# A change to a kernel

A Trainium2 kernel in raw Bass. Each change is traced through the code before it is run; then its result is given, and at the end why.

## The inputs

From the reference program:

~~~python
D_MODEL = 1024
BATCH = 1
SEQ = 256
DEPTH = 2
MIX_W = D_MODEL // 4
N_BRANCH = 4
CHUNK = 64
EPS = 1e-6
ROPE_BASE = 10000.0
CONV_K = 4
RET_HEADS = 4
RET_DK = MIX_W // RET_HEADS
RET_DV = MIX_W // RET_HEADS
SSD_HEADS = 4
SSD_P = MIX_W // SSD_HEADS
SSD_N = 128
SSD_GROUPS = 2
SSD_CONV_CH = MIX_W + 2 * SSD_GROUPS * SSD_N
GLA_HEADS = 4
GLA_DK = MIX_W // (2 * GLA_HEADS)
GLA_DV = MIX_W // GLA_HEADS
GLA_RANK = 16
GLA_TAU = 16.0
ML_HEADS = 4
ML_DK = MIX_W // ML_HEADS
ML_DV = MIX_W // ML_HEADS
D_FF = 2816
N_EXPERTS = 8
TOP_K = 2
EXPERT_FF = 2816
IN_SIZES = (
    MIX_W, MIX_W, MIX_W, MIX_W,
    MIX_W, SSD_CONV_CH, SSD_HEADS,
    GLA_HEADS * GLA_DK, GLA_HEADS * GLA_DK, MIX_W, MIX_W, GLA_RANK,
    2 * MIX_W, MIX_W, MIX_W, ML_HEADS, ML_HEADS,
    N_BRANCH * D_MODEL,
)
IN_COLS = sum(IN_SIZES)
Q_BLOCK = 128
NEG_INF = -1e30
MLA_HEADS = 8
QK_NOPE = 64
QK_ROPE = 32
V_HEAD = 64
Q_LORA = 256
KV_LORA = 128
ROPE_THETA = 10000.0
POOL_GROUPS = 4
def setup_inputs(seed=0):
    out = dict(first_inputs(seed))
    for name, value in second_inputs(seed + 1).items():
        if name != "x":
            out[name + "_2"] = value
    return out
def setup_inputs(seed=0):
    import zlib
    import numpy as np
    out = dict(_drawn_inputs(seed))
    spreads = {}
    factors = {'ret_norm_g': 4.864,
     'gla_norm_g': 2.789,
     'ml_conv_b': 3.07,
     'ml_b_i': 64.0,
     'ml_norm_g': 8.0,
     'g_cq_2': 5.71,
     'g_ckv_2': 3.471}
    for name, (base, spread) in spreads.items():
        noise = np.random.default_rng([zlib.crc32(name.encode()), seed]).standard_normal(out[name].shape)
        drawn = base * np.exp(spread * noise) if base else spread * noise
        out[name] = jnp.asarray(drawn.astype(out[name].dtype))
    for name, factor in factors.items():
        out[name] = (out[name] * factor).astype(out[name].dtype)
    return out
~~~

## The kernel

This version passes the check below. Parts that the changes do not touch are left out, as marked.

~~~python
import numpy as np
from contextlib import ExitStack
import concourse.bass as bass
from concourse import mybir
F32 = mybir.dt.float32
F32R = mybir.dt.float32r
I32 = mybir.dt.int32
U32 = mybir.dt.uint32
ALU = mybir.AluOpType
ACT = mybir.ActivationFunctionType
AX = mybir.AxisListType
P = 128
T = 2
S = T * P
D = 1024
KD = D // P
EPS = 1e-6
NH = 4
MW = 256
NBR = 4
FF = 2816
FC = 256
NF = FF // FC
NE = 8
# ... lines 25 to 40 left out
NPIECE = 4
GU_PIECES, DN_PIECES = KD * 2 * FC // PIECE, 2 * D // PIECE
def pieces(c):
    return (GU_PIECES + DN_PIECES) * c - DN_PIECES * (c > 0)
ALL_PIECES = (GU_PIECES + DN_PIECES) * NF
# ... lines 46 to 57 left out
    sel = np.zeros((P, NH, P))
# ... lines 59 to 65 left out
    half = 32
# ... lines 67 to 77 left out
    off, at, cols = 0, {}, []
# ... lines 79 to 92 left out
    off, at, cols = 0, {}, []
# ... lines 94 to 126 left out
    gates = lambda b: [("gate", b, h, i) for h in range(2) for i in range(T)]
# ... lines 128 to 153 left out
        self.n, self.maker, self.of = 0, [], {}
# ... lines 155 to 170 left out
        self.index = {j: n for n, j in enumerate(jobs)}
    def filled(self, job):
        return self.fill0 + self.index[job] + 1
    def emptied(self, job):
        n = self.index[job]
        who = self.by[n]
        return who, (self.act0 if who == "act" else self.dve0) + self.by[:n + 1].count(who)
def build(nc, a, out):
# ... lines 179 to 184 left out
    with ctx:
        def sb(name, shape, dt=F32):
            return ctx.enter_context(nc.sbuf_tensor(name, shape, dt))
        def sem(name):
            return ctx.enter_context(nc.semaphore(name))
# ... lines 190 to 192 left out
            xn = xn_memory.enter_context(nc.sbuf_tensor("xn", [P, T, D], F32))
        low_rows = sb("low_rows", [P, 2, D], F32R)
        hT = sb("hT", [P, KD, S])
        hT_hi = sb("hT_hi", [P, KD, S], F32R)
        w_hi = sb("w_hi", [P, NPIECE, PIECE], F32R)
        w_lo = sb("w_lo", [P, NPIECE, PIECE], F32R)
        merged = sb("merged", [P, T, D])
        gates = sb("gates", [P, 2, T, D])
        u_z = sb("u_z", [P, T, MW])
        xs = sb("xs", [P, T, MW])
        scratch = sb("scratch", [P, 512])
# ... lines 204 to 207 left out
        small = sb("small", [P, 160])
# ... lines 209 to 215 left out
        with ExitStack() as mixers_memory:
            def mix(name, shape, dt=F32):
                return mixers_memory.enter_context(nc.sbuf_tensor(name, shape, dt))
# ... lines 219 to 229 left out
        fhT_hi = sb("fhT_hi", [P, 2, S], F32R)
        fhT_lo = sb("fhT_lo", [P, 2, S], F32R)
        xg_lo = sb("xg_lo", [P, KD, P], F32R)
        mrow_all = merged[:, 0, 0:2 * S].rearrange("p (k s) -> p k s", k=2)
        mrow = mrow_all[0:NH]
        def hT_lo(k):
            return low_rows[:, k % 2, (k // 2) * S:(k // 2 + 1) * S]
        def hT_lo_pair(q):
            return low_rows[:, :, q * S:(q + 1) * S]
# ... lines 239 to 241 left out
        ident, tri, ones, after = const("ident"), const("tri"), const("ones"), const("after")
# ... lines 243 to 253 left out
        gla_e, gla_k, gla_q = ch_in[:, 0:4], ch_in[:, 4:8], conv[:, 0:4]
# ... lines 255 to 260 stand in the diff
        em, den, rden = small[:, 44:52], small[:, 52:60], small[:, 60:68]
        negm = small[:, 68:76]
        r_tmp, r_in = small[:, 76:84], small[:, 84:86]
        g0 = gates[:, 0].rearrange("p t d -> p (t d)")
        router = g1[:, 0:64].rearrange("p (k e) -> p k e", k=KD)
        logit, one1, one2, both = (g1[:, 64 + 16 * n:80 + 16 * n].rearrange("p (t e) -> p t e", t=T) for n in range(4))
# ... lines 267 to 275 left out
        sel = g0[:, 4 * S:5 * S].rearrange("p (t s) -> p t s", t=T)
        selT = g0[:, 5 * S:6 * S]
        sel_tmp = g0[:, 6 * S:7 * S]
        xg_hi = hT_hi[:, :, 0:P]
# ... lines 280 to 311 left out
        pb = [ctx.enter_context(nc.psum_tensor(f"pb{n}", [P, 512], F32)) for n in range(4)]
        mb = [ctx.enter_context(nc.psum_tensor(f"mb{n}", [P, 512], F32)) for n in range(4)]
        filled, act_emptied, dve_emptied = sem("pb_filled"), sem("pb_act_emptied"), sem("pb_dve_emptied")
        arrived = [sem(f"w_arrived{n}") for n in range(NSLOT)]
        params_in, x_in, gain_in, ygain_in = sem("params_in"), [sem(f"x_in{i}") for i in range(T)], sem("gain_in"), sem("ygain_in")
# ... lines 317 to 322 stand in the diff
        pre_gain_in, ffn_gain_in = sem("pre_gain_in"), [sem(f"ffn_gain_in{k}") for k in range(2)]
        conv_raw, conv_ready = sem("conv_raw"), sem("conv_ready")
        alpha_mm, sp_abs, sp_exp, soft_ready = sem("alpha_mm"), sem("sp_abs"), sem("sp_exp"), sem("soft_ready")
        cums_mm, g_ready, e_ready, xs_mm, xdt_ready = (sem(s) for s in ("cums_mm", "g_ready", "e_ready", "xs_mm", "xdt_ready"))
# ... lines 327 to 333 left out
        gu_mm, silu_done, h_ready, ht_mm, ht_hi, ht_ready = (sem(s) for s in (
            "gu_mm", "silu_done", "h_ready", "ht_mm", "ht_hi", "ht_ready"))
        w_hi_ready, w_split, w_used, hT_split = (sem(s) for s in ("w_hi_ready", "w_split", "w_used", "hT_split"))
# ... lines 337 to 339 left out
        e_hi_ready, e_split, e_used, xg_hi_ready = (sem(s) for s in ("e_hi_ready", "e_split", "e_used", "xg_hi_ready"))
# ... lines 341 to 343 left out
        sel_ready, gather_mm, xg_ready, selT_ready, scatter_mm, ys_ready = (sem(s) for s in (
            "sel_ready", "gather_mm", "xg_ready", "selT_ready", "scatter_mm", "ys_ready"))
        e_arrived = [sem(f"e_arrived{n}") for n in range(NSLOT)]
        e_silu, e_h, e_ht_mm, e_ht_hi, e_ht = (sem(s) for s in ("e_silu", "e_h", "e_ht_mm", "e_ht_hi", "e_ht"))
        zero_ready, moe_mm, sel_step = sem("zero_ready"), sem("moe_mm"), sem("sel_step")
# ... lines 349 to 362 left out
        BK = []
        base = (0, 0, 0)
        for L in range(2):
            BK.append(Banks(bank_jobs1(), *base, 0))
            base = BK[-1].end
        for L in range(2):
            BK.append(Banks(bank_jobs2(), *base, 0))
            base = BK[-1].end
        PC = Pieces()
        MIX, FFN = [0] * 4, [0] * 3
        for L in range(4):
# ... lines 374 to 380 left out
        def low_done(m):
            return (w_split if PC.maker[m] == "dve" else pool_split), PC.nth(m)
        closing = {}
        n_used, used_at = 0, {}
        for key, m in PC.of.items():
# ... lines 386 to 391 left out
        def place_used(m):
            return (filled, closing[m]) if m in closing else (w_used, used_at[m])
# ... lines 394 to 444 left out
        for L in range(2):
# ... lines 446 to 567 left out
        def _(pool):
            def low_parts(lo, hi):
                for m in range(lo, hi):
                    pool.wait_ge(w_hi_ready, m + 1)
                    nc.gpsimd.tensor_tensor(w_lo[:, m % NPIECE], source[m][0], w_hi[:, m % NPIECE].bitcast(F32),
                                            ALU.subtract).then_inc(pool_split, 1)
# ... lines 574 to 589 left out
                off += n
# ... lines 591 to 597 stand in the diff
                if L:
# ... lines 599 to 605 left out
                low_parts(MIX[L], MIX[L] + 40)
# ... lines 607 to 613 stand in the diff
            for l in range(2):
                L, n = 2 + l, 5 + 4 * l
# ... lines 616 to 621 stand in the diff
# ... lines 622 to 637 left out
        def _(pe):
# ... lines 639 to 643 left out
            def open_bank(B, job):
                n = B.index[job]
                if n >= 4:
                    who, v = B.emptied(B.jobs[n - 4])
                    pe.wait_ge(act_emptied if who == "act" else dve_emptied, v)
                return pb[n % 4]
            def turn_jobs(B, first, src, ready):
                for k in range(4):
                    bank = open_bank(B, ("turn", first + k))
                    for i in range(T):
                        pe.wait_ge(*ready(i))
                    for kk in range(2):
                        for i in range(T):
# ... lines 657 to 662 stand in the diff
                if spec[0] == "ch":
                    for n, (col, m) in enumerate(spec[1]):
# ... lines 665 to 679 left out
            def acted(B, job):
                who, v = B.emptied(job)
                pe.wait_ge(act_emptied if who == "act" else dve_emptied, v)
            def split_product(o, a_hi, a_lo, n, cols, start, stop):
                hi, lo = w_hi[:, n % NPIECE, cols], w_lo[:, n % NPIECE, cols]
# ... lines 685 to 690 stand in the diff
                    m = PC.of[(L,) + key + (q,)]
                    if q == 0:
                        for i in range(T):
                            open_bank(B, key + (i,))
                    pe.wait_ge(*low_done(m))
                    for i in range(T):
                        it = slice(i * P, (i + 1) * P)
                        bank = pb[B.index[key + (i,)] % 4]
                        for kk in range(2):
                            k = 2 * q + kk
# ... lines 701 to 707 stand in the diff
# ... lines 708 to 864 left out
            def ffn(u):
                for c in range(NF + 1):
                    g = u * NF + c
                    if c:
                        for i in range(T):
                            pe.wait_ge(h_ready, T * g - T + i + 1)
                        for kk in range(2):
# ... lines 872 to 880 stand in the diff
                            pe.wait_ge(ht_ready, g)
                        m = FFN[u] + n
                        pe.wait_ge(*low_done(m))
                        for i in range(T):
# ... lines 885 to 892 left out
                            else:
# ... lines 894 to 900 stand in the diff
# ... lines 901 to 916 left out
# ... lines 917 to 937 stand in the diff
                                ins = turn(mb[3][:, kk * P:(kk + 1) * P], fh[:, 0, kk * P:(kk + 1) * P], ident)
# ... lines 939 to 947 left out
                        else:
                            kk = q - GU_PIECES
                            for h in range(2):
                                ins = split_product(mb[h][:], fhT_hi[:, kk, 0:P], fhT_lo[:, kk, 0:P], n,
# ... lines 952 to 968 stand in the diff
# ... lines 969 to 1115 left out
            for L in range(2):
# ... lines 1117 to 1128 left out
                    pe.wait_ge(perch_ready, 1)
# ... lines 1130 to 1143 stand in the diff
                B = BK[L]
                turn_jobs(B, 0, xn, lambda i: (xn_ready, T * n + i + 1))
                for k in range(4):
                    acted(B, ("turn", k))
# ... lines 1148 to 1158 stand in the diff
            f = nc.scalar.activation
            def square_sums(n, ready):
                if n:
                    act.wait_ge(xn_ready, T * n)
# ... lines 1163 to 1186 stand in the diff
                    job = ("proj", c, j)
                    bank = pb[B.index[job] % 4]
                    cp = lambda dst, src, fn=ACT.Copy, sc=1.0: (dst, src, fn, sc)
# ... lines 1190 to 1226 left out
            def high_to(m):
                high_parts(made[0], m)
                made[0] = m
# ... lines 1230 to 1335 left out
            def experts():
# ... lines 1337 to 1339 left out
                with act.Fori(0, n_pass) as t:
                    def high_parts(lo, hi):
                        for n in range(lo, hi):
# ... lines 1343 to 1345 left out
                            act.wait_ge(e_used, t * ALL_PIECES + place_free(n) + NPIECE)
# ... lines 1347 to 1356 stand in the diff
                            at = min(pieces(c) + 3, ALL_PIECES)
                            act.wait_ge(e_ht_mm, t * NF + c)
                            f(fhT_hi[:, :, 0:P], mb[3][:, 0:2 * P].rearrange("p (k s) -> p k s", k=2), ACT.Copy).then_inc(e_ht_hi, 1)
# ... lines 1360 to 1457 left out
            for L in range(2):
# ... lines 1459 to 1465 left out
                proj(L, 2)
# ... lines 1467 to 1497 stand in the diff
            chain = [0]
            def link(ins):
                chain[0] += 1
                ins.then_inc(dve_step, 1)
                v.wait_ge(dve_step, chain[0])
            def acted(B, job):
                v.wait_ge(act_emptied, B.emptied(job)[1])
            def rsqrt(r, m, done=None):
                t = r_tmp[:, 0:m.shape[1]]
                link(ts(r.bitcast(I32), m.bitcast(I32), 1, None, ALU.arith_shift_right))
                link(ts(r.bitcast(I32), r.bitcast(I32), -1.0, float(0x5F3759DF), ALU.mult, ALU.add))
                for step in range(3):
                    link(tt(t, r, r, ALU.mult))
                    link(stt(out=t, in0=t, scalar=-0.5, in1=m, op0=ALU.mult, op1=ALU.mult))
                    ins = stt(out=r, in0=t, scalar=1.5, in1=r, op0=ALU.add, op1=ALU.mult)
                    if step < 2 or done is None:
                        link(ins)
# ... lines 1515 to 1520 stand in the diff
                return place
            def norm(n, dst=xn):
                v.wait_ge(squares, T * (n + 1))
                link(ts(r_in, ssq, 1.0 / D, EPS, ALU.mult, ALU.add))
                rsqrt(rstd, r_in)
                g = gains_landed(n)
                for i in range(T):
                    stt(out=dst[:, i, :], in0=x[:, i, :], scalar=rstd[:, i:i + 1], in1=g, op0=ALU.mult,
                        op1=ALU.mult).then_inc(xn_ready, 1)
# ... lines 1530 to 1763 left out
            def rope(dst, src, c_, s_, n):
                for i in range(T):
# ... lines 1766 to 1771 left out
                    d = dst(i)
# ... lines 1773 to 1807 stand in the diff
# ... lines 1808 to 1844 left out
            def mixers2(l):
# ... lines 1846 to 1907 left out
# ... lines 1908 to 1923 stand in the diff
                for m in range(lo, hi):
                    v.wait_ge(w_hi_ready, m + 1)
                    low(w_lo[:, m % NPIECE], source[m][0], w_hi[:, m % NPIECE]).then_inc(w_split, 1)
            def low_parts(u, lo, hi):
                low_range(FFN[u] + lo, FFN[u] + hi)
# ... lines 1929 to 1932 left out
            def merged_low(L):
                B = BK[L]
                for q in range(4):
# ... lines 1936 to 1948 stand in the diff
                    g = u * NF + c
# ... lines 1950 to 1954 left out
                    if c < NF:
                        low_parts(u, at, pieces(c + 1) + 1)
                        at = pieces(c + 1) + 1
                        for i in range(T):
                            v.wait_ge(silu_done, T * g + i + 1)
                            if g:
# ... lines 1961 to 1971 stand in the diff
                        if h == 0:
                            link(ins)
# ... lines 1974 to 1980 stand in the diff
                wide = lambda col: col.unsqueeze(2).to_broadcast([P, T, NE])
# ... lines 1982 to 2029 left out
            def experts():
# ... lines 2031 to 2033 left out
                with v.Fori(0, n_pass) as t:
# ... lines 2035 to 2040 left out
                    def low_parts(lo, hi):
                        for m in range(lo, hi):
                            c, q = PIECE_LIST[m]
                            v.wait_ge(e_hi_ready, t * ALL_PIECES + m + 1)
# ... lines 2045 to 2056 stand in the diff
                    v.wait_ge(selT_ready, t + 1)
                    step(ts(slot_no, slot_no, float(P), None, ALU.add))
                    for c in range(NF + 1):
# ... lines 2060 to 2069 left out
                        if c == 0:
# ... lines 2071 to 2073 left out
                            select_places(step)
# ... lines 2075 to 2082 stand in the diff
                    v.wait_ge(rows_turned, 1)
                    cp(perch[:], mb[0][:, 0:P]).then_inc(perch_ready, 1)
                    v.wait_ge(perch_ready, 1)
# ... lines 2086 to 2112 stand in the diff
          "w_in_2", "g_pre_mix_2", "g_cq_2", "g_ckv_2", "w_uq_2", "w_ukv_2", "pool_w_2", "pool_scale_2", "g_sgu_v_2", "sgu_w_2",
# ... lines 2114 to 2128 left out
~~~

## The check

Each version is built for the chip and then run in the instruction-level simulator with its race detector on. The run must end, and the outputs must be finite and agree with the reference within bounds. A version can fail by a data race, a semaphore race, a deadlock, NaN or inf, wrong values, a read of memory that it has not written, or a refusal by the build. The simulator fills memory that was never written with NaN and refuses most reads of bytes that still belong to an earlier tile.

## Change 1, to the kernel above

~~~diff
--- before.py
+++ after.py
@@ -255,6 +255,7 @@
         fsg, fh = xs, u_z
         ret_qk = conv[:, 6:10]
         ssq, rstd, ssq_half = small[:, 0:2], small[:, 2:4], small[:, 136:140]
+        ssq_gained, rstd_out, m_out, h_out, t_out = (small[:, 140 + 2 * n:142 + 2 * n] for n in range(5))
         hs, hr = small[:, 4:12], small[:, 12:20]
         dA = small[:, 20:28]
         e_tok, nb_tok = small[:, 28:36], small[:, 36:44]
@@ -317,6 +318,7 @@
         stored = sem("stored")
         dve_step = sem("dve_step")
         squares, xn_ready = sem("squares"), sem("xn_ready")
+        half_ready, half_turned, tile_down = sem("half_ready"), sem("half_turned"), sem("tile_down")
         rows_turned, perch_ready, ea_ready = sem("rows_turned"), sem("perch_ready"), sem("ea_ready")
         x_ready = sem("x_ready")
         ident_in, tables_in, first_gain_in, rstd_ready = sem("ident_in"), sem("tables_in"), sem("first_gain_in"), sem("rstd_ready")
@@ -591,7 +593,9 @@
             pool.dma_start(alpha_w[:], a["gla_w_alpha"].rearrange("l r n -> r l n")).then_inc(params_in, 16)
             def load_gain(n, src):
                 place, landed, _, former = GAINS[n]
-                if former is not None:
+                if n == 6:
+                    pool.wait_ge(x_ready, 3 * T)
+                elif former is not None:
                     pool.wait_ge(xn_ready, T * (former + 1))
                 pool.dma_start(place, src.partition_broadcast(P)).then_inc(landed, 16)
             for L in range(2):
@@ -607,7 +611,8 @@
             pool.wait_ge(merged_ready, 2)
             pool.dma_start(router, a["router_w"][0].rearrange("(k p) e -> p k e", p=P)).then_inc(router_in, 16)
             load_gain(4, a["final_norm_g"])
-            pool.wait_ge(filled, BK[1].filled(("turn", 7)))
+            pool.wait_ge(filled, BK[1].filled(("turn", 11)))
+            pool.wait_ge(xn_ready, T * 4)
             load_gain(5, a["g_pre_mix_2"][0])
             pool.wait_ge(gla_put, 10)
             pool.dma_start(cst2, cdram2[:, :]).then_inc(cst2_in, 16)
@@ -616,6 +621,7 @@
                 if l:
                     load_gain(n, a["g_pre_mix_2"][l])
                 load_gain(n + 1, a["g_post_mix_2"][l])
+                pool.wait_ge(xn_ready, T * (n + 1))
                 low_parts(MIX[L], MIX[L] + 4)
                 pool.wait_ge(merged_ready, 2 + l)
                 for lo, w, name in ((0, MW, "g_cq_2"), (MW, P, "g_ckv_2"), (MW + P, MW, "g_sgu_v_2")):
@@ -657,6 +663,16 @@
                             ins = turn(bank[:, kk * S + i * P:kk * S + (i + 1) * P],
                                        src[:, i, (2 * k + kk) * P:(2 * k + kk + 1) * P], ident)
                     ins.then_inc(filled, 1)
+            def turn_half(L, half):
+                B = BK[L]
+                for k in (2 * half, 2 * half + 1):
+                    bank = open_bank(B, ("turn", 8 + k))
+                    pe.wait_ge(half_ready, 4 * L + 2 * half + T)
+                    for kk in range(2):
+                        for i in range(T):
+                            ins = turn(bank[:, kk * S + i * P:kk * S + (i + 1) * P],
+                                       merged[:, i, (2 * k + kk) * P:(2 * k + kk + 1) * P], ident)
+                    ins.then_inc(half_turned if half == 0 else filled, 1)
             def proj_job(B, job, w, chunk_lo, width, spec):
                 bank = open_bank(B, job)
                 wv = w[:, 0:KD * width].rearrange("p (k n) -> p k n", k=KD)
@@ -685,6 +701,23 @@
                 mm(o, a_hi, hi, start=start, stop=False)
                 mm(o, a_lo, hi, start=False, stop=False)
                 return mm(o, a_hi, lo, start=False, stop=stop)
+            def split_by_tile(L, key):
+                B = BK[L]
+                for i in range(T):
+                    it = slice(i * P, (i + 1) * P)
+                    bank = open_bank(B, key + (i,))
+                    for q in range(4):
+                        m = PC.of[(L,) + key + (q,)]
+                        if i == 0:
+                            pe.wait_ge(*low_done(m))
+                        for kk in range(2):
+                            k = 2 * q + kk
+                            ins = split_product(bank[:], hT_hi[:, k, it], hT_lo(k)[:, it], m, slice(kk * 512, (kk + 1) * 512),
+                                                k == 0, k == KD - 1)
+                        if q == 3:
+                            ins.then_inc(filled, 1)
+                        elif i == T - 1:
+                            ins.then_inc(w_used, 1)
             def split_jobs(L, key, qs):
                 B = BK[L]
                 for q in qs:
@@ -701,7 +734,7 @@
                             ins = split_product(bank[:], hT_hi[:, k, it], hT_lo(k)[:, it], m, slice(kk * 512, (kk + 1) * 512),
                                                 k == 0, k == KD - 1)
                         if q == 3:
-                            ins.then_inc(filled, 1)
+                            ins.then_inc(filled, 3 if L < 2 and key == ("wout", 1) and i == T - 1 else 1)
                     if q < 3:
                         ins.then_inc(w_used, 1)
             def chunk(L, c):
@@ -872,9 +905,27 @@
                             for i in range(T):
                                 ins = turn(mb[2][:, kk * S + i * P:kk * S + (i + 1) * P], fh[:, i, kk * P:(kk + 1) * P], ident)
                         ins.then_inc(ht_mm, 1)
+                    if c == NF:
+                        pe.wait_ge(ht_ready, g)
+                        for i in range(T):
+                            it = slice(i * P, (i + 1) * P)
+                            for kk in range(2):
+                                m = FFN[u] + pieces(NF) + kk
+                                if i == 0:
+                                    pe.wait_ge(*low_done(m))
+                                for h in range(2):
+                                    ins = split_product(pb[2 * i + h][:], fhT_hi[:, kk, it], fhT_lo[:, kk, it], m,
+                                                        slice(h * 512, (h + 1) * 512), False, kk == 1)
+                                if i == T - 1:
+                                    ins.then_inc(w_used, 1)
+                                elif kk == 1:
+                                    ins.then_inc(tile_down, 1)
+                        continue
                     for n, (pc, q) in enumerate(PIECE_LIST):
                         if pc != c:
                             continue
+                        if u == 0 and c == 0 and q == 1:
+                            turn_half(0, 1)
                         if c == 0:
                             pe.wait_ge(hT_split, 4 * u + q + 1)
                         if q == GU_PIECES:
@@ -894,7 +945,7 @@
                                 kk = q - GU_PIECES
                                 for h in range(2):
                                     ins = split_product(pb[2 * i + h][:], fhT_hi[:, kk, it], fhT_lo[:, kk, it], m,
-                                                        slice(h * 512, (h + 1) * 512), c == 1 and kk == 0, c == NF and kk == 1)
+                                                        slice(h * 512, (h + 1) * 512), c == 1 and kk == 0, False)
                         ins.then_inc(w_used, 1)
             def experts():
                 pe.wait_ge(router_in, 16)
@@ -917,21 +968,24 @@
                 for n in range(4):
                     ins = mm(pb[n][:], ident, scratch[:], start=True, stop=False, skip_group_check=True)
                     if n == 2:
-                        ins.then_inc(scatter_mm, 1)
+                        ins.then_inc(scatter_mm, T)
                     if n == 3:
                         ins.then_inc(e_used, NPIECE)
-                def gather():
-                    for k in range(KD):
+                def gather(half):
+                    for k in range(4 * half, 4 * half + 4):
                         for i in range(T):
-                            ins = mm(mb[3 - k // 4][:, (k % 4) * P:(k % 4 + 1) * P], xn[:, i, k * P:(k + 1) * P], sel[:, i],
+                            ins = mm(mb[2 + half][:, (k % 4) * P:(k % 4 + 1) * P], xn[:, i, k * P:(k + 1) * P], sel[:, i],
                                      start=i == 0, stop=i == T - 1)
                     ins.then_inc(gather_mm, 1)
                 pe.wait_ge(sel_ready, 1)
-                gather()
+                gather(0)
+                gather(1)
                 n_pass = passes(pe)
                 with pe.Fori(0, n_pass) as t:
-                    pe.wait_ge(xg_ready, t + 1)
+                    pe.wait_ge(xg_ready, 2 * t + 1)
                     for n, (c, q) in enumerate(PIECE_LIST):
+                        if (c, q) == (0, 2):
+                            pe.wait_ge(xg_ready, 2 * t + 2)
                         if c and n == pieces(c):
                             pe.wait_ge(e_h, t * NF + c)
                             for kk in range(2):
@@ -952,17 +1006,16 @@
                                                     slice(h * 512, (h + 1) * 512), c == 1 and kk == 0, c == NF and kk == 1)
                         ins.then_inc(e_used, 1)
                     pe.wait_ge(sel_ready, t + 2)
-                    gather()
+                    gather(0)
                     pe.wait_ge(ys_ready, 2 * t + 2)
                     pe.wait_ge(selT_ready, t + 1)
                     for i in range(T):
                         for h in range(2):
                             ins = mm(pb[2 * i + h][:], selT[:, i * P:(i + 1) * P], ys[:, h * 512:(h + 1) * 512], start=False,
-                                     stop=False, skip_group_check=True)
-                    ins.then_inc(scatter_mm, 1)
-                for n in range(4):
-                    ins = mm(pb[n][:], ident, scratch[:], start=False, stop=True, skip_group_check=True)
-                ins.then_inc(moe_mm, 1)
+                                     stop=True, skip_group_check=True)
+                        ins.then_inc(scatter_mm, 1)
+                    gather(1)
+                mm(mb[0][:, 0:1], ident, scratch[:, 0:1], start=True, stop=True).then_inc(moe_mm, 1)
             def gate2(L, b, *ns):
                 for n in ns:
                     gate(L, b, n // 2, n % 2)
@@ -1130,14 +1183,16 @@
                 mixers(L)
                 turn_jobs(B, 4, merged, lambda i: (merged_ready, L + 1))
                 acted(B, ("turn", 7))
-                for h in range(2):
-                    split_jobs(L, ("wout", h), range(4))
-                turn_jobs(B, 8, xn, lambda i: (xn_ready, 4 * L + 2 + i + 1))
-                for k in range(4):
-                    acted(B, ("turn", 8 + k))
+                split_jobs(L, ("wout", 0), range(4))
+                split_jobs(L, ("wout", 1), range(2))
+                turn_half(L, 0)
+                split_jobs(L, ("wout", 1), range(2, 4))
                 if L == 0:
                     ffn(0)
                 else:
+                    turn_half(L, 1)
+                    for k in range(4):
+                        acted(B, ("turn", 8 + k))
                     experts()
             for l in range(2):
                 L, n = 2 + l, 5 + 4 * l
@@ -1148,11 +1203,16 @@
                 mixers2(l)
                 turn_jobs(B, 4, merged, lambda i: (merged_ready, L + 1))
                 acted(B, ("turn", 7))
-                for h in range(2):
-                    split_jobs(L, ("wout", h), range(4))
-                turn_jobs(B, 8, xn, lambda i: (xn_ready, T * (n + 2) + i + 1))
+                split_jobs(L, ("wout", 0), range(4))
+                split_by_tile(L, ("wout", 1))
                 for k in range(4):
-                    acted(B, ("turn", 8 + k))
+                    bank = open_bank(B, ("turn", 8 + k))
+                    pe.wait_ge(half_ready, 4 * L + T + k // 2 + 1)
+                    for kk in range(2):
+                        for i in range(T):
+                            ins = turn(bank[:, kk * S + i * P:kk * S + (i + 1) * P],
+                                       merged[:, i, (2 * k + kk) * P:(2 * k + kk + 1) * P], ident)
+                    ins.then_inc(filled, 1)
                 ffn(1 + l)
         @block.scalar
         def _(act):
@@ -1163,24 +1223,31 @@
                 for i in range(T):
                     act.wait_ge(*ready(i))
                     f(gates[:, 0, i, :], x[:, i, :], ACT.Square, accum_out=ssq[:, i:i + 1]).then_inc(squares, 1)
-            def bank_squares(n, bank):
+            def bank_square(h, i, bank, ready):
+                act.wait_ge(*ready)
+                ins = f(gates[:, 0, i, h * 512:(h + 1) * 512], bank[:], ACT.Square, accum_out=ssq_half[:, 2 * h + i:2 * h + i + 1])
+                if h:
+                    ins.then_inc(squares, 1)
+            def down_squares(n, u):
                 act.wait_ge(xn_ready, T * n)
-                for h in range(2):
-                    for i in range(T):
-                        src, ready = bank(h, i)
-                        act.wait_ge(*ready)
-                        ins = f(gates[:, 0, i, h * 512:(h + 1) * 512], src[:], ACT.Square, accum_out=ssq_half[:, 2 * h + i:2 * h + i + 1])
-                        if h:
-                            ins.then_inc(squares, 1)
+                for i in range(T):
+                    for h in range(2):
+                        bank_square(h, i, pb[2 * i + h], (tile_down, u + 1) if i == 0 else place_used(FFN[u] + ALL_PIECES - 1))
             def empty(B, job, *moves):
                 act.wait_ge(filled, B.filled(job))
                 for dst, src, fn, sc in moves:
                     ins = f(dst, src, fn, scale=sc)
                 ins.then_inc(act_emptied, 1)
-            def turned(B, first, dst=hT):
-                for k in range(4):
+            def turned(B, first, dst=hT, ks=range(4)):
+                for k in ks:
                     bank = pb[B.index[("turn", first + k)] % 4]
                     empty(B, ("turn", first + k), (dst[:, 2 * k:2 * k + 2, :].rearrange("p k s -> p (k s)"), bank[:], ACT.Copy, 1.0))
+            def turned_early(L, dst):
+                B = BK[L]
+                for k in range(2):
+                    bank = pb[B.index[("turn", 8 + k)] % 4]
+                    act.wait_ge(half_turned, 2 * L + k + 1)
+                    f(dst[:, 2 * k:2 * k + 2, :].rearrange("p k s -> p (k s)"), bank[:], ACT.Copy).then_inc(act_emptied, 1)
             def proj(L, c):
                 B = BK[L]
                 for j, spec in enumerate(CHUNKS1[c][2]):
@@ -1347,10 +1414,9 @@
                             f(w_hi[:, n % NPIECE], expert_piece(c, q), ACT.Copy).then_inc(e_hi_ready, 1)
                     high_parts(0, 3)
                     at = 3
-                    act.wait_ge(gather_mm, t + 1)
                     for n in range(2):
-                        ins = f(xg_hi[:, 4 * n:4 * n + 4], mb[3 - n][:].rearrange("p (k s) -> p k s", k=4), ACT.Copy)
-                    ins.then_inc(xg_hi_ready, 1)
+                        act.wait_ge(gather_mm, 2 * t + n + 1)
+                        f(xg_hi[:, 4 * n:4 * n + 4], mb[2 + n][:].rearrange("p (k s) -> p k s", k=4), ACT.Copy).then_inc(xg_hi_ready, 1)
                     for c in range(NF + 1):
                         if c:
                             high_parts(at, min(pieces(c) + 3, ALL_PIECES))
@@ -1467,31 +1533,46 @@
                 mixers(L)
                 merged_turned(L)
                 high_to(MIX[L] + 48)
+                added = lambda i: (dve_emptied, BK[L].emptied(("wout", 1, i))[1])
                 if L == 0:
                     high_to(FFN[0] + 2)
-                square_sums(2 * L + 1, lambda i: (dve_emptied, BK[L].emptied(("wout", 1, i))[1]))
-                turned(BK[L], 8, hT_hi if L == 0 else hT)
-                if L == 0:
+                    turned_early(L, hT_hi)
                     high_to(FFN[0] + NPIECE)
+                    turned(BK[L], 8, hT_hi, (2, 3))
+                    square_sums(1, added)
                     ffn(0)
                 else:
+                    turned_early(L, hT)
+                    square_sums(3, added)
+                    turned(BK[L], 8, hT, (2, 3))
                     experts()
+                    act.wait_ge(moe_mm, 1)
                     square_sums(4, lambda i: (x_ready, T + i + 1))
+                    for i in range(T):
+                        act.wait_ge(xn_ready, T * 4 + i + 1)
+                        f(gates[:, 1, i, :], xn[:, i, :], ACT.Square, accum_out=ssq_gained[:, i:i + 1]).then_inc(squares, 1)
             for l in range(2):
                 L, n = 2 + l, 5 + 4 * l
-                square_sums(n, lambda i: (xn_ready, T * (n - 1) + i + 1))
+                if l:
+                    square_sums(n, lambda i: (xn_ready, T * (n - 1) + i + 1))
                 high_to(MIX[L] + 4)
                 turned(BK[L], 0)
                 hT_high(L)
                 mixers2(l)
                 merged_turned(L)
                 high_to(MIX[L] + 44)
-                bank_squares(n + 1, lambda h, i: (pb[BK[L].index[("wout", h, i)] % 4], (filled, BK[L].filled(("wout", h, i)))))
+                out = lambda h, i: (h, i, pb[BK[L].index[("wout", h, i)] % 4], (filled, BK[L].filled(("wout", h, i))))
+                act.wait_ge(xn_ready, T * (n + 1))
+                bank_square(*out(0, 0))
+                bank_square(*out(0, 1))
+                bank_square(*out(1, 0))
+                high_to(FFN[1 + l] + 3)
+                bank_square(*out(1, 1))
                 high_to(FFN[1 + l] + NPIECE)
+                turned(BK[L], 8, hT_hi)
                 square_sums(n + 2, lambda i: (xn_ready, T * (n + 1) + i + 1))
-                turned(BK[L], 8, hT_hi)
                 ffn(1 + l)
-                bank_squares(n + 3, lambda h, i: (pb[2 * i + h], place_used(FFN[1 + l] + ALL_PIECES - 1)))
+                down_squares(n + 3, 1 + l)
         @block.vector
         def _(v):
             tt, ts, stt, cp = nc.vector.tensor_tensor, nc.vector.tensor_scalar, nc.vector.scalar_tensor_tensor, nc.vector.tensor_copy
@@ -1515,6 +1596,16 @@
                     else:
                         ins.then_inc(done[0], 1)
                         v.wait_ge(*done)
+            def factor(i):
+                r, t, hm, m = (col[:, i:i + 1] for col in (rstd_out, t_out, h_out, m_out))
+                link(tt(m, ssq_half[:, i:i + 1], ssq_half[:, 2 + i:3 + i], ALU.add))
+                link(ts(hm, m, -0.5 / D, -0.5 * EPS, ALU.mult, ALU.add))
+                link(ts(m, m, 1.0 / D, EPS, ALU.mult, ALU.add))
+                link(ts(r.bitcast(I32), m.bitcast(I32), 1, None, ALU.arith_shift_right))
+                link(ts(r.bitcast(I32), r.bitcast(I32), -1.0, float(0x5F3759DF), ALU.mult, ALU.add))
+                for step in range(3):
+                    link(stt(out=t, in0=r, scalar=r, in1=hm, op0=ALU.mult, op1=ALU.mult))
+                    link(stt(out=r, in0=t, scalar=1.5, in1=r, op0=ALU.add, op1=ALU.mult))
             def gains_landed(n):
                 place, landed, count, _ = GAINS[n]
                 v.wait_ge(landed, count)
@@ -1773,35 +1864,73 @@
                     tt(d[:, :, 0], pc[:, :, 0], ps_[:, :, 1], ALU.subtract)
                     ins = tt(d[:, :, 1], pc[:, :, 1], ps_[:, :, 0], ALU.add)
                 return ins
-            def scale_by_gain(n):
-                if n:
-                    v.wait_ge(xn_ready, T * n)
-                g = gains_landed(n)
-                for i in range(T):
-                    tt(xn[:, i, :], x[:, i, :], g, ALU.mult).then_inc(xn_ready, 1)
             def row_factors(n, u):
                 v.wait_ge(squares, T * (n + 1))
                 link(ts(r_in, ssq, 1.0 / D, EPS, ALU.mult, ALU.add))
                 rsqrt(rstd, r_in, (rstd_ready, u + 1))
-            def post_norm(n, bank, B=None):
+            def post_mixers(n, L):
+                B = BK[L]
+                g, g_next = gains_landed(n), gains_landed(n + 1)
+                cols = [slice(h * 512, (h + 1) * 512) for h in range(2)]
+                def gained(h, i):
+                    v.wait_ge(filled, B.filled(("wout", h, i)))
+                    link(tt(merged[:, i, cols[h]], pb[B.index[("wout", h, i)] % 4][:], g[:, cols[h]], ALU.mult))
+                gained(0, 0)
+                gained(0, 1)
+                for i in range(T):
+                    gained(1, i)
+                    v.wait_ge(squares, T * n + i + 1)
+                    factor(i)
+                    for h in range(2):
+                        xv = x[:, i, cols[h]]
+                        ins = stt(out=xv, in0=merged[:, i, cols[h]], scalar=rstd_out[:, i:i + 1], in1=xv, op0=ALU.mult, op1=ALU.add)
+                        if i:
+                            ins.then_inc(dve_emptied, 2)
+                            v.wait_ge(dve_emptied, B.emptied(("wout", h, 1))[1])
+                        else:
+                            link(ins)
+                        tt(merged[:, i, cols[h]], xv, g_next[:, cols[h]], ALU.mult).then_inc(half_ready, 1)
+                    v.wait_ge(half_ready, 4 * L + 2 * i + 2)
+                    ts(t_out[:, i:i + 1], rstd_out[:, i:i + 1], 1.0, None, ALU.mult).then_inc(xn_ready, 1)
+                v.wait_ge(xn_ready, T * (n + 1))
+                ts(t_out, rstd_out, 1.0, None, ALU.mult).then_inc(xn_ready, T)
+            def post_ffn(n, u):
+                g = gains_landed(n)
+                for i in range(T):
+                    v.wait_ge(*((tile_down, u + 1) if i == 0 else place_used(FFN[u] + ALL_PIECES - 1)))
+                    for h in range(2):
+                        cs = slice(h * 512, (h + 1) * 512)
+                        link(tt(merged[:, i, cs], pb[2 * i + h][:], g[:, cs], ALU.mult))
                 v.wait_ge(squares, T * (n + 1))
                 link(tt(ssq, ssq_half[:, 0:2], ssq_half[:, 2:4], ALU.add))
                 link(ts(r_in, ssq, 1.0 / D, EPS, ALU.mult, ALU.add))
                 rsqrt(rstd, r_in)
-                g = gains_landed(n)
-                for h in range(2):
-                    for i in range(T):
-                        cs = slice(h * 512, (h + 1) * 512)
-                        ins = stt(out=xn[:, i, cs], in0=bank(h, i)[:], scalar=rstd[:, i:i + 1], in1=g[:, cs], op0=ALU.mult,
-                                  op1=ALU.mult)
-                        if B is None:
-                            link(ins)
-                        else:
-                            ins.then_inc(dve_emptied, 1)
-                        if h:
-                            if B is not None:
-                                v.wait_ge(dve_emptied, B.emptied(("wout", 1, i))[1])
-                            tt(x[:, i], x[:, i], xn[:, i], ALU.add).then_inc(xn_ready, 1)
+                for i in range(T):
+                    stt(out=x[:, i], in0=merged[:, i], scalar=rstd[:, i:i + 1], in1=x[:, i], op0=ALU.mult,
+                        op1=ALU.add).then_inc(xn_ready, 1)
+            def final_and_first():
+                v.wait_ge(moe_mm, 1)
+                g, g_next = gains_landed(4), gains_landed(5)
+                v.wait_ge(x_ready, 2 * T)
+                for i in range(T):
+                    tt(xn[:, i, :], x[:, i, :], g, ALU.mult).then_inc(xn_ready, 1)
+                v.wait_ge(xn_ready, 5 * T)
+                v.wait_ge(squares, 5 * T)
+                link(ts(r_in, ssq, 1.0 / D, EPS, ALU.mult, ALU.add))
+                rsqrt(rstd, r_in)
+                link(tt(r_in, rstd, rstd, ALU.mult))
+                v.wait_ge(squares, 6 * T)
+                link(tt(r_in, r_in, ssq_gained, ALU.mult))
+                link(ts(r_in, r_in, 1.0 / D, EPS, ALU.mult, ALU.add))
+                rsqrt(rstd_out, r_in)
+                link(tt(rstd_out, rstd_out, rstd, ALU.mult))
+                for i in range(T):
+                    stt(out=xn[:, i, :], in0=xn[:, i, :], scalar=rstd_out[:, i:i + 1], in1=g_next, op0=ALU.mult,
+                        op1=ALU.mult).then_inc(xn_ready, 1)
+                for i in range(T):
+                    stt(out=x[:, i, :], in0=x[:, i, :], scalar=rstd[:, i:i + 1], in1=g, op0=ALU.mult,
+                        op1=ALU.mult).then_inc(x_ready, 1)
+                v.wait_ge(x_ready, 3 * T)
             def merge2(L, b):
                 B = BK[L]
                 for h in range(2):
@@ -1908,16 +2037,18 @@
                 take_att(l, 1)
                 low_range(MIX[L] + 36, MIX[L] + 40)
                 merge2(L, 3)
-            def add_out(L):
+            def add_out(L, h):
                 B = BK[L]
-                for h in range(2):
-                    for i in range(T):
-                        job = ("wout", h, i)
-                        v.wait_ge(filled, B.filled(job))
-                        xv = x[:, i, h * 512:(h + 1) * 512]
-                        ins = tt(xv, xv, pb[B.index[job] % 4][:], ALU.add)
-                        ins.then_inc(dve_emptied, 1)
-                v.wait_ge(dve_emptied, B.emptied(("wout", 1, 1))[1])
+                cs = slice(h * 512, (h + 1) * 512)
+                for i in range(T):
+                    job = ("wout", h, i)
+                    v.wait_ge(filled, B.filled(job))
+                    tt(x[:, i, cs], x[:, i, cs], pb[B.index[job] % 4][:], ALU.add).then_inc(dve_emptied, 1)
+                v.wait_ge(dve_emptied, B.emptied(("wout", h, 1))[1])
+                g = gains_landed(2 * L + 1)
+                for i in range(T):
+                    tt(merged[:, i, cs], x[:, i, cs], g[:, cs], ALU.mult).then_inc(half_ready, 1)
+                v.wait_ge(half_ready, 4 * L + 2 * h + T)
             def low(dst, src, hi):
                 return tt(dst, src, hi.bitcast(F32), ALU.subtract)
             def low_range(lo, hi):
@@ -1936,13 +2067,22 @@
                     v.wait_ge(mT_hi_ready, 4 * L + q + 1)
                     low(hT_lo_pair(q), pb[B.index[("turn", 4 + q)] % 4][:].rearrange("p (k s) -> p k s", k=2),
                         hT_hi[:, 2 * q:2 * q + 2]).then_inc(dve_emptied, 1)
+            def low_turned(L, u, k):
+                B = BK[L]
+                acted(B, ("turn", 8 + k))
+                low(hT_lo_pair(k), pb[B.index[("turn", 8 + k)] % 4][:].rearrange("p (k s) -> p k s", k=2),
+                    hT_hi[:, 2 * k:2 * k + 2]).then_inc(hT_split, 1)
             def ffn(u):
-                B = BK[(0, 2, 3)[u]]
-                for k in range(4):
-                    job = ("turn", 8 + k)
-                    acted(B, job)
-                    low(hT_lo_pair(k), pb[B.index[job] % 4][:].rearrange("p (k s) -> p k s", k=2),
-                        hT_hi[:, 2 * k:2 * k + 2]).then_inc(hT_split, 1)
+                L = (0, 2, 3)[u]
+                if u == 0:
+                    low_parts(u, 2, 3)
+                    low_turned(L, u, 2)
+                    low_turned(L, u, 3)
+                    low_parts(u, 3, NPIECE)
+                else:
+                    for k in range(4):
+                        low_parts(u, k, k + 1)
+                        low_turned(L, u, k)
                 row_factors((1, 7, 11)[u], u)
                 at = NPIECE
                 for c in range(NF + 1):
@@ -1961,11 +2101,11 @@
                                 v.wait_ge(ht_mm, g)
                             stt(out=fh[:, i, :], in0=mb[i][:, FC:2 * FC], scalar=rstd[:, i:i + 1], in1=fsg[:, i, :], op0=ALU.mult,
                                 op1=ALU.mult).then_inc(h_ready, 1)
-                v.wait_ge(*place_used(FFN[u] + ALL_PIECES - 1))
                 if u == 0:
-                    add_banks()
-            def add_banks():
-                for i in range(T):
+                    add_banks(lambda i: v.wait_ge(*((tile_down, 1) if i == 0 else place_used(FFN[0] + ALL_PIECES - 1))))
+            def add_banks(ready):
+                for i in range(T):
+                    ready(i)
                     for h in range(2):
                         xv = x[:, i, h * 512:(h + 1) * 512]
                         ins = tt(xv, xv, pb[2 * i + h][:], ALU.add)
@@ -1974,7 +2114,7 @@
                     ins.then_inc(x_ready, 1)
             def route():
                 v.wait_ge(logits_mm, 1)
-                link(cp(logit.rearrange("p t e -> p (t e)"), mb[0][:, 0:2 * NE]))
+                link(tt(logit, mb[0][:, 0:2 * NE].rearrange("p (t e) -> p t e", t=T), rstd.unsqueeze(2).to_broadcast([P, T, NE]), ALU.mult))
                 cp(slot_no, const("iotap")).then_inc(e_split, ALL_PIECES)
                 v.wait_ge(e_split, ALL_PIECES)
                 rk = const("rank8").unsqueeze(1).to_broadcast([P, T, NE])
@@ -2045,12 +2185,11 @@
                             low(w_lo[:, m % NPIECE], expert_piece(c, q), w_hi[:, m % NPIECE]).then_inc(e_split, 1)
                     low_parts(0, 3)
                     at = 3
-                    v.wait_ge(xg_hi_ready, t + 1)
                     for half in range(2):
-                        ins = low(xg_lo[:, 4 * half:4 * half + 4], mb[3 - half][:].rearrange("p (k s) -> p k s", k=4),
-                                  xg_hi[:, 4 * half:4 * half + 4])
-                    ins.then_inc(xg_ready, 1)
-                    v.wait_ge(scatter_mm, t + 1)
+                        v.wait_ge(xg_hi_ready, 2 * t + half + 1)
+                        low(xg_lo[:, 4 * half:4 * half + 4], mb[2 + half][:].rearrange("p (k s) -> p k s", k=4),
+                            xg_hi[:, 4 * half:4 * half + 4]).then_inc(xg_ready, 1)
+                    v.wait_ge(scatter_mm, 2 * t + 2)
                     step(stt(out=selT, in0=quad_b[:, 0], scalar=slot_no, in1=quad_b[:, 2], op0=ALU.is_equal, op1=ALU.mult))
                     step(stt(out=sel_tmp, in0=quad_b[:, 1], scalar=slot_no, in1=quad_b[:, 3], op0=ALU.is_equal, op1=ALU.mult))
                     tt(selT, selT, sel_tmp, ALU.add).then_inc(selT_ready, 1)
@@ -2075,8 +2214,7 @@
                     v.wait_ge(e_used, t * ALL_PIECES + ALL_PIECES + NPIECE)
                     cp(ys[:, 512:1024], mb[1][:]).then_inc(ys_ready, 1)
                 assert n[0] == 7, n[0]
-                v.wait_ge(moe_mm, 1)
-                add_banks()
+                add_banks(lambda i: v.wait_ge(scatter_mm, n_pass * T + (1 + i)))
             for L in range(2):
                 norm(2 * L)
                 if L == 0:
@@ -2086,27 +2224,34 @@
                 mixers(L)
                 merged_low(L)
                 low_range(MIX[L] + 44, MIX[L] + 48)
-                add_out(L)
+                add_out(L, 0)
                 if L == 0:
-                    scale_by_gain(1)
-                    low_parts(0, 0, NPIECE)
+                    low_parts(0, 0, 1)
+                    low_turned(0, 0, 0)
+                    low_turned(0, 0, 1)
+                    low_parts(0, 1, 2)
+                    add_out(0, 1)
+                    ts(t_out, rstd, 1.0, None, ALU.mult).then_inc(xn_ready, T)
                     ffn(0)
                 else:
-                    norm(3)
+                    add_out(1, 1)
+                    v.wait_ge(squares, T * 4)
+                    link(ts(r_in, ssq, 1.0 / D, EPS, ALU.mult, ALU.add))
+                    rsqrt(rstd, r_in)
+                    for i in range(T):
+                        ts(xn[:, i, :], merged[:, i, :], rstd[:, i:i + 1], None, ALU.mult).then_inc(xn_ready, 1)
                     experts()
-            norm(4, x)
-            v.wait_ge(xn_ready, T * 5)
+            final_and_first()
             for l in range(2):
                 L, n = 2 + l, 5 + 4 * l
-                norm(n)
+                if l:
+                    norm(n)
                 mixers2(l)
                 merged_low(L)
                 low_range(MIX[L] + 40, MIX[L] + 44)
-                post_norm(n + 1, lambda h, i: pb[BK[L].index[("wout", h, i)] % 4], BK[L])
-                scale_by_gain(n + 2)
-                low_parts(1 + l, 0, NPIECE)
+                post_mixers(n + 1, L)
                 ffn(1 + l)
-                post_norm(n + 3, lambda h, i: pb[2 * i + h])
+                post_ffn(n + 3, 1 + l)
 INPUTS = ["x", "mix_norm_g", "w_in", "ret_norm_g", "ssd_conv_w", "ssd_conv_b", "ssd_dt_bias", "ssd_a_log", "ssd_d", "ssd_norm_g",
           "gla_w_alpha", "gla_b_alpha", "gla_norm_g", "ml_conv_w", "ml_conv_b", "ml_b_i", "ml_b_f", "ml_norm_g", "w_branch", "w_out",
           "ffn_norm_g", "ffn_w1", "ffn_w3", "ffn_w2", "router_w", "moe_w1", "moe_w3", "moe_w2", "final_norm_g",
~~~

### Trace

1. Hunks in order.
- `small[:, 140:150]` gets five new column pairs.
- New semaphores `half_ready`, `half_turned`, `tile_down`.
- Pool: gain 6 waits `x_ready` 3T; gain 5 waits turn 11 and `xn_ready` 8; a wait precedes the Pool `low_parts`.
- PE: `turn_half` and `split_by_tile`; `filled` +3 on the last `wout` 1 tile for L<2; the last down chunk goes tile by tile; `gather` is halved into mb[2], mb[3]; `scatter_mm` counts T per pass; the closing matmul goes to mb[0].
- ACT: `bank_square`, `down_squares`, `turned_early`; squares of `xn` into `ssq_gained`.
- DVE: `factor`, `post_mixers`, `post_ffn`, `final_and_first`, `add_out` by halves, `low_turned`, scaled logits, `add_banks` by tile.

2. `xn_ready`, T=2. norm(0) gives 2; L=0's dummy `ts(t_out, rstd...)` adds 2, giving 4; norm(2) gives 6; L=1's scaling gives 8. `final_and_first` gives 10, then 12. `post_mixers(6)` adds 1 and 1 (14), then T (16); `post_ffn(8)` gives 18; norm(9) 20; then 22, 24, 26. `square_sums(7)` waits 14, then `T*6+i+1` = 13, 14, both after the x updates. PE's `turn_jobs` at n=5 waits 11 and 12, the two final `stt`. Counts agree.

3. `squares`: n=0..4 give 10; the gained squares give 12, standing in for n=5, which `if l:` skips. n=6 gives 14, and `factor(i)` waits `T*n+i+1` = 13, 14. n=7 gives 16, which `row_factors(7)` waits. n=8 gives 18, which `post_ffn` waits.

4. Do early turns 8 and 9 upset `filled`? They increment `half_turned` instead, and `wout` (1,1) adds 3, landing on turn 9's value; turns 10 and 11 add 1 each. ACT waits `half_turned` at `2*L+k+1`: 1, 2, then 3, 4. Turn 8 takes the bank of job `wout` (0,0) if the four `wout` jobs directly precede the turns, as every bank wait here implies; `add_out(L, 0)` empties it. Consistent.

5. Does the early turn overwrite operands of `wout` 1? When `turn_half(L, 0)` runs, PE has finished q=0,1. For L=0 `turned_early` writes `hT_hi[:, 0:4]`, and `low_turned` pairs 0 and 1 write `hT_lo` for k=0..3. The remaining q=2,3 read k=4..7. Disjoint.

6. Is there a cycle at L=0? ACT's `high_to(FFN[0] + 2)` needs two slots, freed by `wout` 1 q=0,1 before the turn. DVE lowers piece 0, then turns 0 and 1, piece 1, then `add_out(0, 1)`. PE does q=2,3 and FFN q=0, then `turn_half(0, 1)` waits `half_ready` 4, which `add_out(0, 1)` supplies without anything from FFN q=0. ACT next fills pieces 2 and 3 and copies turns 10 and 11. No cycle.

7. `split_by_tile`: tile 0 needs four pieces at once, and NPIECE is 4. Releases come at i=1: three `w_used`, then `filled`. Count and order are unchanged. ACT fills FFN pieces 0..2 before the (1,1) square, after PE releases q=0..2.

8. `post_mixers`: all four `gained` reads are linked. For i=1, `dve_emptied` goes e+2, then e+4, matching the waits on `wout` (0,1) and (1,1). Could PE overwrite a bank ACT is still squaring? DVE waits the second square before either increment, and ACT is FIFO. `half_ready` runs (0,0), (0,1), (1,0), (1,1) in (tile, half); PE's `4*L+3` gives both tiles' first half, `4*L+4` the rest.

9. ACT's `bank_square` and DVE's `gained` now wait on the same `filled` and can read one bank together; `down_squares` and `post_ffn` likewise. The old `post_norm` waited the squares first. The Trainium skill's PSUM page says reads by two engines on one bank and quadrant collide on hardware. Is it a data race here? Both only read, so memory ordering is intact; whether the check flags read against read does not follow from the printed lines. This stays open.

10. `factor`: hm = -0.5(m/D+EPS); t = r·r·hm; r = (t+1.5)r. That is the Newton step, and each link is waited. It reads `ssq_half` columns i and 2+i, as `bank_square` writes.

11. Last down chunk: PE waits `ht_ready` (u+1)·NF. Tile 0 runs kk=0,1 and increments `tile_down`; tile 1 releases each piece. DVE reads pb[0], pb[1] while PE writes pb[2], pb[3], which are other banks. All four accumulate with start=False and stop at kk=1. `tile_down` reaches u+1.

12. Expert gathers, t=0: `gather_mm` 1 and 2, `xg_hi_ready` 1 and 2, `xg_ready` 1 and 2. PE starts q=0 after `xg_ready` 1, when mb[2] has been lowered, and q=2 after the second half. mb[3] is turned into only at c≥1. At pass end `gather(0)` follows `e_h` t·NF+NF, and `gather(1)` follows the scatter. The next pass's `xg_hi` write follows `gather_mm`, so PE has read the former `xg_hi`. The use of mb[2] for the expert products is in lines left out.

13. `scatter_mm`: the start gives 2 and each pass adds 2. DVE's `2*t+2` is met at 2, then 4. The final `add_banks` waits `n_pass*T+1` and `+2`, the last pass's two tiles. The dropped identity matmul added what `scratch` holds; its filling is left out, but it seeds the same banks, so zero is implied. `moe_mm` now follows all PE reads of `xn`, and mb[0] was released by `ys_ready`.

14. Routing: hT now holds x·g without the row factor, so `route` multiplies logits by `rstd`, one PSUM input only; `xn` is merged·rstd for the gather. DVE writes `xn` before the later `sel_ready` on the same FIFO.

15. `final_and_first`: `xn` = x·g. The second factor is rsqrt(rstd²·ssq_gained/D+EPS)·rstd, which is the norm of x·g·rstd. `xn` and x are rewritten after `squares` 12, so ACT has read both. Gain 6 waits `x_ready` 6, after gain 4's second use. Gain 5 needs turn 11 and `xn_ready` 8, both reached earlier, so no cycle.

16. GAINS' places and formers, the Pool load of gain 7, and other names in `small` columns 140..149 are in lines left out.

17. No printed line gives a certain failure. The riskiest new access is turn 8's overwrite of a bank under squares, closed by `v.wait_ge(squares, T * n + i + 1)` ahead of `dve_emptied`; the shared reads of step 9 are the main remaining doubt. A pass is the forecast.

Verdict before the run: it passes the check (chance of passing: 66 in 100).

### Result

The version failed with a data race.

~~~text
PsumBankConflict: PSUM bank conflict (core 0): DVE READ(pb0) and the earlier Activation READ(pb0) both use PSUM bank 0, partitions 0-31, and nothing orders them: the earlier instruction is Activation instruction #1220 and engine DVE is only synchronized with Activation instructions through #1219.
Prior Instruction I-10525 : ACT Activation wait:S[pb_filled]>=199 out=[dt.float32@gates_set:[[4096, 128], [1, 512]], dt.float32@small_set+136:[[160, 128], [1, 1]]] in=[dt.float32@pb0_set:[[512, 128], [1, 512]], 0, 1, 0] func=ActivationFunctionType.Square 
Current Instruction I-13776 : DVE TensorTensor wait:S[pb_filled]>=199 out=[dt.float32@merged_set:[[2048, 128], [1, 512]]] in=[dt.float32@pb0_set:[[512, 128], [1, 512]], dt.float32@gain_set:[[1024, 128], [1, 512]]] op=AluOpType.mult  update:S[dve_step]++1
~~~

## Trying a fix

Step 9 of the trace left this open. DVE's `gained` read of pb0 (I-13776) and ACT's `bank_square` read (I-10525) both wait only `pb_filled` 199; DVE knows ACT through #1219, not #1220. Each `squares` wait must precede the reads, in `post_ffn` too.

~~~diff
--- before.py
+++ after.py
@@ -1876,9 +1876,10 @@
                     v.wait_ge(filled, B.filled(("wout", h, i)))
                     link(tt(merged[:, i, cols[h]], pb[B.index[("wout", h, i)] % 4][:], g[:, cols[h]], ALU.mult))
+                v.wait_ge(squares, T * n + 1)
                 gained(0, 0)
                 gained(0, 1)
                 for i in range(T):
+                    v.wait_ge(squares, T * n + i + 1)
                     gained(1, i)
-                    v.wait_ge(squares, T * n + i + 1)
                     factor(i)
                     for h in range(2):
@@ -1899,4 +1900,5 @@
                 for i in range(T):
                     v.wait_ge(*((tile_down, u + 1) if i == 0 else place_used(FFN[u] + ALL_PIECES - 1)))
+                    v.wait_ge(squares, T * n + i + 1)
                     for h in range(2):
                         cs = slice(h * 512, (h + 1) * 512)
~~~

ACT squares (0,0), (0,1), (1,0), (1,1) in order, so `squares` at T*n+1 covers the first three banks and T*n+2 the last; in `down_squares` each count covers both banks of a tile. ACT needs nothing from the delayed DVE reads before it posts these counts, so no cycle appears. Counts are unchanged. The remaining risk is a second fault later in the run, in left-out gain places or `small` columns, since the check stopped at this one. Chance of passing: 72 in 100.

The patched version passed the check.

The run confirms that the added `squares` waits remove the conflict, and the later `post_ffn` reads also raised none; no hunk was run alone, and the patched version was not run on a chip. The conflict in `post_ffn` is read from the code, since the first run stopped in `post_mixers`. The argument above that no cycle appears also rests on left-out lines, such as the waits in ACT's `high_parts`, which runs between the squares of (1,0) and (1,1); the run bears it out only by ending. The patch cures the fault with more order than needed: in `post_mixers` both h=0 products now wait for the square of (1,0), giving up their overlap with `wout` (1,0). In `post_ffn` the (0,i) product likewise waits for square (1,i).

## Why change 1 failed

The deciding rule, in the message and the Trainium skill's PSUM page, is that two engines may not use one bank and quadrant at once, two reads included. Before the change `post_norm` began with `v.wait_ge(squares, T * (n + 1))`, which put every DVE read of these banks after ACT's square.

A run on a chip can go wrong as well: that page measured ScalarE reads against VectorE reads raising `PSUM_COLLISION` with wrong data when the accesses overlapped.

The trace in hindsight. Step 9 reached the fault and left it open. It recalled the skill's rule and even noted that the old `post_norm` waited first, then argued "Both only read, so memory ordering is intact" and treated flagging as unknown. The run reported the `PsumBankConflict` as a data race, so the open question of step 9 was the fault and the forecast of a pass was wrong.

Of a bank under a square, step 8 asked only whether PE could overwrite it; its `squares` wait comes after `gained(1, i)` and cannot order the reads before it. Step 17 therefore ranked a closed overwrite as the riskiest access and reduced the open pair to a doubt. Step 11 showed DVE and PE on different banks but not DVE and ACT on the same one.

To carry over. When a change moves a PSUM read ahead of a wait, list the other engines that use that bank, readers included. Two engines released by the same PE semaphore value are not ordered against each other by that value; if nothing else orders them, their accesses to one bank and quadrant are a conflict.
